# A change to a kernel

A Trainium2 kernel in raw Bass. Each change is traced through the code before it is run; then its result is given, and at the end why.

## The inputs

From the reference program:

~~~python
D_MODEL = 1024
BATCH = 1
SEQ = 512
DEPTH = 2
CHUNK = 64
N_META = 16
N_A = DEPTH // 2
N_B = DEPTH - N_A
D_FF = 2816
POOL_WINDOWS = (2, 4, 8, 16)
N_POOL_GROUPS = len(POOL_WINDOWS)
POOL_GROUP = D_MODEL // N_POOL_GROUPS
N_HEADS = 8
QK_NOPE = 64
QK_ROPE = 32
V_HEAD = 64
KV_RANK = 256
Q_RANK = 384
ROPE_THETA = 10000.0
Q_BLOCK = 128
EPS = 1e-6
DEPTH_2 = 1
HEAD_DIM = 64
W_ATTN = N_HEADS * HEAD_DIM
C_CONF = D_MODEL // 2
CONF_WIDTH = 31
C_SC = D_MODEL // 2
SC_WIDTH = 3
N_BRANCH = 3
D_FF_2 = ((8 * D_MODEL + 2) // 3 + 255) // 256 * 256
BLOCK_Q = 128
SPLIT_SIZES = (W_ATTN, W_ATTN, W_ATTN, C_CONF, C_CONF, C_SC, C_SC, C_SC, N_BRANCH * D_MODEL)
SPLIT_IDX = tuple(int(i) for i in np.cumsum(SPLIT_SIZES)[:-1])
N_IN = int(sum(SPLIT_SIZES))
_drawn_inputs = setup_inputs
def setup_inputs(seed=0):
    out = dict(first_inputs(seed))
    for name, value in second_inputs(seed + 1).items():
        if name != "x":
            out[name + "_2"] = value
    return out
def setup_inputs(seed=0):
    import zlib
    import numpy as np
    out = dict(_drawn_inputs(seed))
    spreads = {}
    factors = {'kv_in_norm': 3.573,
     'kv_latent_norm': 3.584,
     'q_latent_norm': 4.994,
     'q_norm_g_2': 7.58,
     'k_norm_g_2': 7.648,
     'conf_dw_b_2': 5.107,
     'conf_ln_g_2': 3.375,
     'conf_ln_b_2': 8.0,
     'gate_b_2': 8.0}
    for name, (base, spread) in spreads.items():
        noise = np.random.default_rng([zlib.crc32(name.encode()), seed]).standard_normal(out[name].shape)
        drawn = base * np.exp(spread * noise) if base else spread * noise
        out[name] = __import__('jax').numpy.asarray(drawn.astype(out[name].dtype))
    for name, factor in factors.items():
        out[name] = (out[name] * factor).astype(out[name].dtype)
    return out
~~~

## The kernel

This version passes the check below. Parts that the changes do not touch are left out, as marked.

~~~python
# ... lines 1 to 3 stand in the diff
from concourse import mybir
F32 = mybir.dt.float32
F32R = mybir.dt.float32r
ALU = mybir.AluOpType
ACT = mybir.ActivationFunctionType
AX_X = mybir.AxisListType.X
P = 128
D = 1024
KD = D // P
SEQ = 512
NT = SEQ // P
NMETA = 16
T1 = SEQ + NMETA
HALF = T1 // 2
CUT = SEQ // 2
XROW = {T1: 272, SEQ: SEQ // 2}
FF = 2816
PAIRS = (2, 3, 3, 3)
FMAX = 2 * max(PAIRS)
KP = KD // 2
NH, DN, DR, DV = 8, 64, 32, 64
# ... lines 25 to 32 left out
CW = 512
CT = CW // P
CONV, SCW = 31, 3
BRANCHES = (0, 2, 1)
RING = 5
# ... lines 38 to 43 stand in the diff
TURN = (3, 1, 2, 0)
POOL_W = (2, 4, 8, 16)
C_ID, C_NTRI, C_NONE, C_ONE, C_HEAD, C_MASK = (i * P for i in range(6))
C_MAIN = 6 * P
BAND = 2 * P
# ... lines 49 to 70 left out
    def at(self, eng, name):
        return self.value[eng, name] if self.known else 1
# ... lines 73 to 85 left out
    def __init__(self, stage, j, raw=None, add=None):
        self.stage, self.j, self.raw, self.add = stage, j, raw, add
def units():
# ... lines 89 to 93 left out
    def ffn(f):
        for part, pairs in enumerate(PAIRS):
            st = f"gu{f}{part}"
            for it in range(pairs):
                base, order = len(out), turns(part, it)
# ... lines 99 to 126 left out
U0 = {}
# ... lines 128 to 162 left out
LAST_BANKS = {("T", NH - 1, 2): 4, ("T", NH - 1, 3): 5, ("V", NH - 2, 0): 0}
PT_ROW, PT_HEAD = 3 * P, 13 * P
WO_AHEAD = 3
def mla_order():
    steps = [(h, i) for h in range(NH) for i in range(NT)]
    queries = {(0, 0): 2, (0, 1): 3, (1, 1): 4, (2, 1): 5, (3, 1): 6, (4, 1): 7}
    order = [("Q", 0, 0), ("Q", 1, 0)]
    for n, (hd, i) in enumerate(steps):
# ... lines 171 to 179 left out
        if i == 0 and hd >= 3 and hd % 2:
            order.append(("V", hd - 3, 0))
        if (hd, i) in queries:
            order.append(("Q", queries[hd, i], 0))
    last = NH - 1
    return order + [("p", last, 3), ("T", last, 1), ("W", 0, 0), ("T", last, 2),
                    ("T", last, 3), ("high", last, 0), ("W", 1, 0), ("V", last - 1, 0), ("o", last - 1, 0), ("W", 2, 0)]
# ... lines 187 to 197 stand in the diff
def program(nc, w, out, C):
    C.start()
    at = C.at
    ctx = ExitStack()
    with ctx:
# ... lines 203 to 206 left out
        def place(name, shape, dt=F32, at=None):
            size = int(np.prod(shape[1:])) * 4
            size = (size + 31) // 32 * 32
            if at is None:
                at = top[0]
                top[0] += size
                assert top[0] <= limit, (name, top[0], limit)
            return nc.alloc_sbuf_tensor_at(name, list(shape), dt, offset=at)
# ... lines 215 to 231 left out
        spH_at = top[0]
# ... lines 233 to 244 left out
        zs = zone(KD * SEQ * 4)
# ... lines 246 to 266 left out
        za = zx
# ... lines 268 to 290 left out
        prob = place("prob", [P, 4, T1], F32, z1 + 4 * T1 * 4)
        hbw = CONV - 1 + SEQ
        scw = SCW - 1 + SEQ
        zk = za + 2 * CT * SEQ * 4
        zc = zk + 2 * CT * SEQ * 4
# ... lines 296 to 311 stand in the diff
        hscale = place("hscale", [P, SEQ], F32R, z1 + 5 * T1 * 4)
        maskR = place("maskR", [P, 2, P], F32R, zs + (NT * CW + SEQ + tri[NT]) * 4)
        assert NT * CW + SEQ + tri[NT] + 2 * P <= KD * SEQ
        conv = place("conv", [P, CT, SEQ], F32, zc)
        hcr = place("hcr", [P, CT, SEQ], F32, zc + CT * SEQ * 4)
        q2 = place("q2", [P, CT, SEQ], F32, zk)
        k2 = place("k2", [P, CT, SEQ], F32, zk + CT * SEQ * 4)
        o2 = q2
        o2L = place("o2L", [P, CT, SEQ], F32R, zk)
        o2H = place("o2H", [P, CT, SEQ], F32R, zk + CT * SEQ * 4)
# ... lines 322 to 330 left out
        mgL = place("mgL", [P, KD - 2, SEQ], F32R, zc)
        mgL2 = place("mgL2", [P, 2, SEQ], F32R, zx + KD * SEQ * 8 + xbytes[SEQ])
        def merged_low(d):
            return mgL[:, d, :] if d < KD - 2 else mgL2[:, d - KD + 2, :]
        zt = place("zt", [P, NT + 1, D], F32, zx + 2 * xbytes[T1])
        bands = place("bands", [P, len(POOL_W), BAND], F32, zx + 2 * xbytes[T1] + FMAX * T1 * 8)
        zout = [(t, min(t + ZSTEP, T1)) for t in range(0, T1, ZSTEP)]
# ... lines 338 to 349 stand in the diff
        none_ = cst[:, C_NONE:C_NONE + P]
        ones = cst[:, C_ONE:C_ONE + P]
        hsum = cst[:, C_HEAD:C_HEAD + P]
        mask = cst[:, C_MASK:C_MASK + P]
        def pairs(ap):
# ... lines 355 to 361 stand in the diff
            at = hd % 3 * PT_HEAD + j * PT_ROW
            return pT[:, at + j * P:at + SEQ]
        def pt_column(hd, i):
            at = hd % 3 * PT_HEAD + i * P
            return pT[:, at:at + (i + 1) * PT_ROW].rearrange("p (j q) -> p j q", j=i + 1)[:, :, 0:P]
# ... lines 367 to 370 left out
        def flat(s):
            return ps[:, 2 * s:2 * s + 2, :].rearrange("p c n -> p (c n)")
        def f32(ap):
            return ap.bitcast(F32)
# ... lines 375 to 384 left out
        pe_done = sem("pe_done")
        dve_done = sem("dve_done")
        act_done = sem("act_done")
# ... lines 388 to 406 left out
        def _(sp):
            def load_x(k):
                sp.dma_start(h[:, k:k + 2, :], w["tokens"][:, k:k + 2, :]).then_inc(s_x[k // 2], 16)
            def load(src):
                r = next_load[0]
                next_load[0] += 1
                if r >= RAW:
                    for u in USERS[r - RAW]:
                        if UNITS[u].raw is None:
                            sp.wait_ge(dve_done, at("dve", f"sum:{u}"))
                        else:
                            sp.wait_ge(h_done, u + 1)
                            if u in BY_DVE:
                                sp.wait_ge(dve_done, at("dve", f"low:{u}"))
                            else:
                                sp.wait_ge(lo_in[u % RING], 16 * SLOT_ADDS[u])
# ... lines 423 to 428 left out
            def load_ffn(f):
                gate, up, down = ffn_weights(f)
                row = 0
                for part, n in enumerate(PAIRS):
                    for it in range(n):
                        c = (row + 2 * it) * P
                        pieces = (((gate, 0), (gate, 1), (up, 0), (up, 1)) if part == it == 0 else
                                  ((gate, 0), (up, 0), (up, 1), (gate, 1)))
                        for i, (wt, e) in enumerate(pieces):
                            load(kpart(wt, e * KP, KP, c, c + 2 * P))
                            if f == part == it == 0 and i < 3:
# ... lines 440 to 442 left out
                                else:
                                    sp.dma_start(cst[:, :], w["consts"]).then_inc(s_c, 16)
# ... lines 445 to 448 left out
            sp.dma_start(gains[:, :], w["gains"]).then_inc(s_g, 16)
            load_ffn(0)
            sp.dma_start(bands[:, :, :], w["bands"]).then_inc(s_b, 16)
# ... lines 452 to 456 left out
            sp.wait_ge(dve_done, at("dve", f"up:gu1{len(PAIRS) - 1}:{PAIRS[-1] - 1}"))
            sp.dma_start(tab[:, :, :], w["tables"]).then_inc(s_t, 16)
# ... lines 459 to 472 left out
            for e in range(4):
                load_pair(SEC["qk"[e // 2]] + 2 * (e % 2) * P)
                if e == 1:
                    sp.wait_ge(dve_done, at("dve", f"up:gu3{len(PAIRS) - 1}:{PAIRS[-1] - 1}"))
                    sp.dma_start(heads[0:HROWS, :], w["heads"]).then_inc(s_h, 16)
# ... lines 478 to 494 left out
            for k in range(KD - 1):
                sp.wait_ge(dve_done, at("dve", f"h:f4out:{k}"))
                sp.dma_start(out[k], x2[:, k, :]).then_inc(s_out, 16)
            for c, name in enumerate(("h:f4out:half", f"h:f4out:{KD - 1}")):
                half = slice(c * SEQ // 2, (c + 1) * SEQ // 2)
                sp.wait_ge(dve_done, at("dve", name))
                sp.dma_start(out[KD - 1][:, half], x2[:, KD - 1, half]).then_inc(s_out, 16)
            sp.wait_ge(s_out, 16 * (KD + 1))
        @block.gpsimd
        def _(pool):
            given = [0]
            def lows(upto):
                while given[0] < min(upto, NUNITS):
                    u = given[0]
                    given[0] += 1
                    if UNITS[u].raw is None or u in BY_DVE:
                        continue
                    pool.wait_ge(n_done, ADDS[u])
                    nc.gpsimd.dma_start(wL[:, u % RING, :], raw[:, UNITS[u].raw % RAW, :],
                                        accum_op=ALU.add).then_inc(lo_in[u % RING], 16)
# ... lines 515 to 521 stand in the diff
                C.tick("pe", name)
            def free(s):
                if owner[s]:
                    eng, ev = owner[s]
                    pe.wait_ge({"dve": dve_done, "act": act_done}[eng], at(eng, ev))
            def ahead(n):
                return TURN[(count[0] + n) % SLOTS]
            def group(name, reader=None, s=None):
                if s is None:
                    s = ahead(0)
                    count[0] += 1
                free(s)
                owner[s] = reader or ("dve", "rd:" + name)
                C.slot[name] = s
                return s
            def product(s, T, wcol, sl, rhs, start, stop):
                aH_, aL_ = rhs
                parts = [(0, CUT), (CUT, T1)] if T == T1 else [(0, T)]
                wh, wl = wH[:, sl, wcol:wcol + P], wL[:, sl, wcol:wcol + P]
# ... lines 541 to 547 stand in the diff
            def weights(u):
                if UNITS[u].raw is None or u in BY_DVE:
                    pe.wait_ge(dve_done, at("dve", f"low:{u}"))
                else:
                    pe.wait_ge(h_done, u + 1)
# ... lines 553 to 562 left out
            def stats(name, s, src, lhs, ev):
                pe.wait_ge(dve_done, at("dve", ev))
                for n, ap in enumerate(src):
                    T = ap.shape[1]
                    cuts = [(0, CUT), (CUT, T1)] if T == T1 else [(0, T)]
                    for c, (a, b) in enumerate(cuts):
                        to = CUT if T == T1 and c == 0 else 0
                        ins = nc.tensor.matmul(ps[:, 2 * s + c, to:to + b - a], lhs, ap[:, a:b],
                                               start=n == 0, stop=n == len(src) - 1,
                                               skip_group_check=True)
# ... lines 573 to 582 left out
            def first_iteration(f):
# ... lines 584 to 598 left out
                for p, only in runs:
# ... lines 600 to 603 left out
                    for j, k in ([(j, k) for k in range(KP) for j in range(2)] if p == "g1" else
# ... lines 605 to 607 left out
                        if what == "g" and j == 0:
                            pe.wait_ge(dve_done, at("dve", f"xp:f{f}:{4 * e + k}"))
# ... lines 610 to 612 left out
                        for q, (lhs, x) in enumerate(((wh, bH), (wh, bL), (wl, bH))):
                            for half in range(2):
                                ins = nc.tensor.matmul(ps[:, 2 * s + half, 0:TH], lhs, x[:, b + half, k, :],
                                                       start=e == k == q == 0,
                                                       stop=e == 1 and k == KP - 1 and q == 2,
                                                       skip_group_check=True)
# ... lines 619 to 622 left out
            def ffn(f):
# ... lines 624 to 628 left out
                for part, n in enumerate(PAIRS):
                    st = f"gu{f}{part}"
                    for it in range(n):
# ... lines 632 to 637 left out
                        for i, p in enumerate(turns(part, it)):
# ... lines 639 to 645 left out
                            elif p == 6:
                                s = x
                                pe.wait_ge(act_done, at("act", f"{st}:{it}:c1"))
                            elif p == 3:
                                s = y
                                pe.wait_ge(act_done, at("act", f"{st}:{it}:c5"))
# ... lines 652 to 816 left out
            def clear(b):
                if readers[b]:
                    eng, ev = readers[b]
                    pe.wait_ge({"dve": dve_done, "act": act_done}[eng], at(eng, ev))
# ... lines 821 to 843 left out
            for what, hd, i in mla_order():
# ... lines 845 to 848 left out
                if what == "Q":
# ... lines 850 to 852 left out
                    b0, _ = banks(f"uq:{hd}", ("dve", f"rd:uq:{hd}"))
                    for k in range(KQ):
                        if hd == 0:
                            pe.wait_ge(dve_done, at("dve", f"rd:dq:{k}"))
# ... lines 857 to 863 left out
                if what == "W":
                    if hd == 0:
                        pe.wait_ge(dve_done, at("dve", f"ol{NH - 4}"))
# ... lines 867 to 870 left out
                if what == "S":
                    b0, b1 = banks(name, ("act", f"mla:e{hd}:{i}"), 2 if w > BANK else 1)
                    if i == 0:
                        pe.wait_ge(act_done, at("act", f"kcat{hd}"))
                        pe.wait_ge(dve_done, at("dve", f"qcat{hd}"))
# ... lines 876 to 880 left out
                elif what == "T":
                    pe.wait_ge(dve_done, at("dve", f"mla:p{hd}:{i}"))
                    b0, _ = banks(name, ("act", f"mla:t{hd}:{i}"), 1, LAST_BANKS.get((what, hd, i)))
# ... lines 884 to 890 left out
                else:
                    pe.wait_ge(act_done, at("act", f"mla:t{hd + 1}:{NT - 1}"))
                    b0, _ = banks(name, ("dve", f"ol{hd}"), 1, LAST_BANKS.get((what, hd, i)))
                    for j in range(NT):
                        for e in range(2):
                            rows, cols = slice(e * DV, (e + 1) * DV), slice((hd + e) * DV, (hd + e + 1) * DV)
                            nc.tensor.matmul(b0[rows, j * P:], vreal[:, j, cols], pt_row(hd + e, j),
                                             start=j == 0, stop=False, skip_group_check=True)
                    pe.wait_ge(act_done, at("act", f"mla:h{hd + 1}"))
                    for e in range(2):
                        rows, cols = slice(e * DV, (e + 1) * DV), slice((hd + e) * DV, (hd + e + 1) * DV)
                        ins = nc.tensor.matmul(b0[rows, :], vmeta[:, cols], pmT[:, e, :],
                                               start=False, stop=True, skip_group_check=True)
                done(ins, name)
            pe.wait_ge(dve_done, at("dve", f"ol{NH - 2}"))
            for d in range(KD):
                if d >= WO_AHEAD:
                    group(f"wo:{d}", None, TURN[d % SLOTS])
                else:
                    owner[TURN[d]] = "dve", f"rd:wo:{d}"
# ... lines 911 to 919 stand in the diff
                for k in ks:
                    if kwait and f == 0:
                        pe.wait_ge(dve_done, at("dve", f"xl:{kwait}:{4 * e + k}"))
                    ins = product(s, SEQ, k * 2 * P + f * P, (u + e) % RING, xs(4 * e + k),
                                  e == 0 and k == 0, e == 1 and k == 3)
                if 3 not in ks:
                    return
                if e == 1:
                    done(ins, f"{stage}:{2 * n + f}")
                elif f == 1:
                    done(ins, f"{stage}:u{u}")
            def mpair(u, stage, n, kwait=None, stats_of=None):
                for e in range(2):
                    if e and stats_of is not None:
                        head_stats(stats_of)
                    for ks in ((range(3), [3]) if kwait and e else (range(4),)):
                        for f in range(2):
                            quarter(u, stage, n, e, f, kwait, ks)
            def head_stats(n):
                for f in range(2 * n, 2 * n + 2):
                    pe.wait_ge(dve_done, at("dve", f"sql:qk:{f}"))
                    for e, part in enumerate((sqH, sqL)):
                        ins = nc.tensor.matmul(ps[0:2 * NH, 1, :], maskR[:, 0, f * 2 * NH:(f + 1) * 2 * NH],
                                               part[:, f % 2, :], start=f == e == 0, stop=f == NH - 1 and e == 1,
                                               skip_group_check=True)
                    done(ins, f"st:qk:{f}")
            def head_scales(a, b):
                for f in range(a, b):
                    pe.wait_ge(dve_done, at("dve", "hr" if f < 3 else f"qkn{f - 3}"))
                    done(nc.tensor.matmul(ps[:, f % 3 * 2 + 3, :], headsR[0:HROWS, f * P:(f + 1) * P],
                                          hscale[0:HROWS, :], start=True, stop=True), f"hr:{f}")
            for n in range(4):
# ... lines 952 to 956 left out
                if n == 2:
                    s = group("rcol")
                    for t in range(NT):
                        ins = nc.tensor.matmul(ps[:, 2 * s, t:t + 1], rs[0:1, t * P:(t + 1) * P],
                                               ones[0:1, 0:1], start=t == 0, stop=t == NT - 1,
                                               skip_group_check=True)
# ... lines 963 to 965 left out
            for j in range(4):
                weights(U0["v"] + j)
                for t in range(NT):
# ... lines 969 to 975 left out
                    if j == 3:
                        done(ins, f"v:{t}")
                if j < 3:
                    done(ins, f"v:u{j}")
                if j == 0:
                    head_stats(3)
                if j == 1:
# ... lines 983 to 1018 stand in the diff
                elif what == "r":
                    sums(*at_)
                elif what == "o":
# ... lines 1022 to 1028 stand in the diff
                for p in range(4):
                    u = U0["br"] + (turn * 4 + p) * 3
                    mpair(u, f"gate{b}", p)
                    weights(u + 2)
                    for e in range(2):
                        s = group(f"y{b}:{2 * p + e}")
                        for k in range(CT):
                            if p == 0 and e == 0:
                                pe.wait_ge(dve_done, at("dve", f"{ready[b]}{k}"))
# ... lines 1038 to 1046 left out
            for p in range(4):
                u = U0["wo2"] + 2 * p
                sl = [group(f"wo2:{2 * p}"), group(f"wo2:{2 * p + 1}")]
                for e in range(2):
                    weights(u + e)
                    for f in range(2):
                        for k in range(4):
                            if p == 0 and f == 0:
                                pe.wait_ge(dve_done, at("dve", f"mgl{4 * e + k}"))
# ... lines 1056 to 1063 left out
        def _(act):
            def fn(ins, *names):
                ins.then_inc(act_done, 1)
                C.tick("act", *names)
            def on_dve(name):
                act.wait_ge(dve_done, at("dve", name))
            def on_pe(name):
                act.wait_ge(pe_done, at("pe", name))
            made, negated = [0], set()
            def negative(u, name=None):
# ... lines 1074 to 1080 left out
                nc.scalar.activation(wL[:, s, :], raw[:, r % RAW, :], ACT.Copy, scale=-1.0).then_inc(n_done, 1)
            def high(u, name=None):
# ... lines 1083 to 1089 left out
                if r is None:
                    on_dve(f"sum:{u}")
                    nc.scalar.activation(wH[:, s, :], wS[:, s, :], ACT.Copy).then_inc(h_done, 1)
# ... lines 1093 to 1095 left out
                nc.scalar.activation(wH[:, s, :], raw[:, r % RAW, :], ACT.Copy).then_inc(h_done, 1)
            def after(stage, j, name):
# ... lines 1098 to 1100 left out
            def prep(p, k, gain, T, squares=True):
# ... lines 1102 to 1106 left out
                if gain:
                    fn(nc.scalar.activation((xH0 if T == T1 else xH)[:, k, 0:T], src(p, k), ACT.Copy,
                                            scale=gcol(*gain, k)), f"xh:{p}:{k}")
            def rows(f, k):
# ... lines 1111 to 1115 left out
            def plain_block(f, k, gain):
                b = XI[(1, 2)[k // KP]]
                fn(nc.scalar.activation(blocks[f][0][:, b:b + 2, k % KP, :], rows(f, k), ACT.Copy,
                                        scale=gcol(*gain, k)), f"xph:f{f}:{k}")
            def scaled_block(f, k, gain):
                fn(nc.scalar.activation(u12s[f][:, k, :], rows(f, KP + k)[:, 1, :], ACT.Copy,
                                        scale=gcol(*gain, KP + k)), f"u:f{f}:{k}")
            def block5(f, k, gain):
                on_dve(f"d5:f{f}:{k}")
                fn(nc.scalar.activation(blocks[f][0][:, XI[5], k, :], d5s[f][:, k, :], ACT.Copy,
                                        scale=gcol(*gain, k)), f"x5h:f{f}:{k}")
            def block6(f, k):
                on_dve(f"t6:f{f}:{k}")
                fn(nc.scalar.activation(blocks[f][0][:, XI[6], k, :], sixes[f][:, k, :], ACT.Copy,
                                        scale=-1.0), f"x6h:f{f}:{k}")
            def block47(f, n):
                for k in range(KP):
                    on_dve(f"t{n}:f{f}:{k}")
                    fn(nc.scalar.activation(blocks[f][0][:, XI[n], k, :], mixes[f][:, k, :], ACT.Copy,
                                            scale=-1.0), f"x{n}h:f{f}:{k}")
# ... lines 1136 to 1326 left out
            for k in range(KKV):
                on_dve("ss:dkv:7")
                act.wait_ge(act_done, at("act", f"clat{k}"))
# ... lines 1330 to 1336 left out
            for k in range(KQ):
# ... lines 1338 to 1340 left out
                fn(nc.scalar.activation(cqH[:, k, 0:SEQ], slot(f"dq:{k}", SEQ), ACT.Copy,
                                        scale=gcol("q_latent_norm", k)), f"cqh:{k}")
# ... lines 1343 to 1355 left out
            def exponential(hd, i):
# ... lines 1357 to 1359 left out
                fn(nc.scalar.activation(t2[:, st, 0:w], scores(hd, i), ACT.Exp,
                                        bias=small[:, 4 * st:4 * st + 1],
                                        accum_out=small[:, 4 * st + 1:4 * st + 2]), f"mla:e{hd}:{i}")
            waiting = None
            for what, hd, i in mla_order() + [("end", 0, 0)]:
                s = C.slot.get(f"mla:{what}{hd}:{i}", 0)
                if waiting and what in ("S", "Q", "V", "end"):
# ... lines 1367 to 1400 left out
            for n in range(4):
# ... lines 1402 to 1407 left out
                for f in (2 * n, 2 * n + 1):
# ... lines 1409 to 1416 left out
                        on_pe(f"st:qk:{f - 2}")
                    fn(nc.scalar.activation(sq[:, f % 2, 0:SEQ], (q2, k2)[f // 4][:, f % 4, :], ACT.Square))
                    fn(nc.scalar.activation(sqH[:, f % 2, :], (q2, k2)[f // 4][:, f % 4, :], ACT.Square),
                       f"sq:qk:{f}")
            on_dve("var:qk")
# ... lines 1422 to 1467 stand in the diff
                        fn(nc.scalar.activation(m[:, x % 2, 0:SEQ], t2[:, x % 2, 0:SEQ], ACT.Sigmoid), f"sig:cf:{x}")
                    behind = None
                if what in ("cf", "sc"):
                    n, e, f = at_
                    if f == 1:
# ... lines 1473 to 1478 stand in the diff
                        on_dve(f"cm:{c}")
                        if c >= 2:
                            on_dve(f"ss:ln:{c - 2}")
                        fn(nc.scalar.activation(sq[:, c % 2, 0:SEQ], conv[:, c, :], ACT.Square), f"sq:ln:{c}")
                elif p == 2:
                    on_dve("rd:st:lnv")
                    fn(nc.scalar.activation(sd[:, 0:SEQ], var[:, 0:SEQ], ACT.Abs_reciprocal_sqrt), "sd:ln")
                elif p == 3:
                    for c in range(CT):
                        on_dve(f"ln:{c}")
                        fn(nc.scalar.activation(hbn[:, c % 2, 0:SEQ], lnt[:, c % 2, 0:SEQ], ACT.Silu,
                                                bias=gcol("conf_ln_b_2", c), scale=gcol("conf_ln_g_2", c)),
                           f"hbn{c}")
                        act.wait_ge(act_done, at("act", f"hbn{c}"))
                        fn(nc.scalar.activation(hbH[:, c, :], hbn[:, c % 2, 0:SEQ], ACT.Copy), f"hbh{c}")
            for turn, b in enumerate(BRANCHES):
                for p in range(4):
# ... lines 1496 to 1498 left out
                    for e in range(2):
                        d = 2 * p + e
                        on_dve(f"rd:gate{b}:{d}")
                        fn(nc.scalar.activation(t2[:, e, 0:SEQ], t1[:, e, 0:SEQ], ACT.Sigmoid,
                                                bias=gcol("gate_b_2", b * KD + d)), f"sig{b}:{d}")
# ... lines 1504 to 1525 left out
        def _(dve):
            V = nc.vector
            def do(ins, *names):
                ins.then_inc(dve_done, 1)
                C.tick("dve", *names)
            def own(name=None):
                dve.wait_ge(dve_done, at("dve", name) if name else C.here("dve"))
            def on_act(name):
                dve.wait_ge(act_done, at("act", name))
            def on_pe(name):
                dve.wait_ge(pe_done, at("pe", name))
# ... lines 1537 to 1549 left out
            def sums(u, name=None):
                if u >= NUNITS or UNITS[u].raw is not None:
                    return
                if name:
                    on_pe(name)
                a, b = UNITS[u].add
                for what, i in (a, b):
                    if what == "raw":
                        dve.wait_ge(raw_in[i % RAW], landed(i))
                    else:
                        own(f"sum:{i}")
                a, b = (raw[:, i % RAW, :] if what == "raw" else wS[:, i % RING, :] for what, i in (a, b))
                do(V.tensor_tensor(wS[:, u % RING, :], a, b, ALU.add), f"sum:{u}")
# ... lines 1563 to 1573 left out
            def after(stage, j, name):
                sums(U0[stage] + j + RING, name)
                lows(U0[stage] + j + RING)
            def rows(f, k):
# ... lines 1578 to 1961 left out
            def query(hd):
                on_pe(f"uq:{hd}")
                do(V.tensor_tensor(qcat[:, hd, 0:SEQ], ps[:, C.slot.get(f"uq:{hd}", 0), :], ss[:, 0:SEQ], ALU.mult),
                   f"rd:uq:{hd}", f"qcat{hd}")
# ... lines 1966 to 1969 left out
            order = mla_order()
# ... lines 1971 to 2051 left out
            hrows = slice(0, 2 * NH)
            on_pe(f"st:qk:{NH - 1}")
            do(V.tensor_scalar(var[hrows, 0:SEQ], ps[hrows, 1, :], 1.0 / DV, EPS, ALU.mult, ALU.add), "var:qk")
            rsqrt(rl[hrows, 0:SEQ], var[hrows, 0:SEQ], sd[hrows, 0:SEQ], "sd:qk")
            own()
            do(V.tensor_copy(hscale[hrows, :], rl[hrows, 0:SEQ]))
            own()
# ... lines 2059 to 2065 stand in the diff
                    t = (q2, k2)[f // 4][:, f % 4, :]
                    do(V.scalar_tensor_tensor(t, t, gcol(("q_norm_g_2", "k_norm_g_2")[f // 4], 0),
                                              ps[:, f % 3 * 2 + 3, :], ALU.mult, ALU.mult), f"qkn{f}")
            own()
            do(V.tensor_tensor(rs2[:, 0:SEQ], rs[:, 0:SEQ], rs[:, 0:SEQ], ALU.mult))
            head_norm(0, 6)
            C.also("dve", "qz0")
# ... lines 2073 to 2105 left out
            def sc(n):
# ... lines 2107 to 2119 left out
                if part == 1:
                    for tap in range(SCW):
                        for e in range(2):
# ... lines 2123 to 2126 left out
                            else:
                                do(V.scalar_tensor_tensor(m[:, e, 0:SEQ], xc[:, e, tap:tap + SEQ], wt,
                                                          m[:, e, 0:SEQ], ALU.mult, ALU.add))
                        own()
                elif part == 2:
                    for e in range(2):
# ... lines 2133 to 2165 stand in the diff
                if behind:
                    if behind[0] == "cf" and behind[1] % 2:
# ... lines 2168 to 2180 stand in the diff
                            wait_taps = 0
                    else:
# ... lines 2183 to 2188 stand in the diff
                    for c in range(CT):
                        do(V.scalar_tensor_tensor(conv[:, c, :], slot("st:mean", SEQ), -1.0 / CW, conv[:, c, :],
                                                  ALU.mult, ALU.add),
                           *([f"cm:{c}"] + (["rd:st:mean"] if c == CT - 1 else [])))
                    for c in range(CT):
                        add_square("ln", c, SEQ)
                elif p == 2:
# ... lines 2196 to 2292 left out
def _layout(inputs):
    a = {n: np.ascontiguousarray(v) for n, v in inputs.items()}
    gains = []
    for n, (_, k) in GAIN.items():
        v = a.pop(n).reshape(-1)
        gains.append(np.tile(v, k * P // v.size).reshape(k, P).T)
# ... lines 2299 to 2303 left out
    head = np.concatenate([np.arange(DN), DN + rope, DN + half])
# ... lines 2305 to 2322 left out
~~~

## The check

Each version is built for the chip and then run in the instruction-level simulator with its race detector on. The run must end, and the outputs must be finite and agree with the reference within bounds. A version can fail by a data race, a semaphore race, a deadlock, NaN or inf, wrong values, a read of memory that it has not written, or a refusal by the build. The simulator fills memory that was never written with NaN and refuses most reads of bytes that still belong to an earlier tile.

## Change 1, to the kernel above

~~~diff
--- before.py
+++ after.py
@@ -1,3 +1,4 @@
+import itertools
 from contextlib import ExitStack
 import numpy as np
 import concourse.bass as bass
@@ -38,6 +39,7 @@
 RAW = 6
 UW = 1024
 SLOTS = 4
+BESIDE = (0, 2, 2.5)
 WARM = 13
 BANK = 512
 NEG = -1.0e30
@@ -187,11 +189,11 @@
 def blend_order():
     quarters = [(st, n, e, f) for st, pairs in (("cf", 4), ("sc", 6)) for n in range(pairs)
                 for e in range(2) for f in range(2)]
-    after = {"z": 3, "r": 1, "o": 1}
-    order = [quarters.pop(0)]
-    for hd in range(NH):
+    after = {"z": 6, "r": 2, "o": 2}
+    order = [quarters.pop(0), quarters.pop(0)]
+    for pair in range(NH // 2):
         for what, n in after.items():
-            order.append((what, hd))
+            order.append((what, pair))
             order += quarters[:n]
             del quarters[:n]
     return order + quarters
@@ -296,16 +298,19 @@
         hb = place("hb", [P, CT, hbw], F32, za + (2 * CT * SEQ - CT * hbw) * 4)
         xc = place("xc", [P, 2, scw], F32, z1 + 6 * T1 * 4)
         tri = [sum(SEQ - i * P for i in range(j)) for j in range(NT + 1)]
-        spls = place("spls", [P, tri[NT]], F32, za)
-        splL = place("splL", [P, tri[NT]], F32R, za)
-        splH = place("splH", [P, tri[NT]], F32R, spH_at)
-        sumR = place("sumR", [P, 2, P], F32R, spH_at + tri[NT] * 4)
-        assert tri[NT] + 2 * P <= 3 * T1
-        assert CT * hbw + tri[NT] <= 2 * CT * SEQ
+        own_at = {"AB": zs + NT * CW * 4, "E": zs + (NT * CW + 2 * SEQ) * 4, "CD": spH_at}
+        high_at = {"AB": za, "E": za + 2 * SEQ * 4, "CD": zc + (CT + 2) * SEQ * 4}
+        width = {x: SEQ if x == "E" else 2 * SEQ for x in own_at}
+        spls = {x: place(f"spl{x}", [P, width[x]], F32, at) for x, at in own_at.items()}
+        splL = {x: place(f"splL{x}", [P, width[x]], F32R, at) for x, at in own_at.items()}
+        splH = {x: place(f"splH{x}", [P, width[x]], F32R, at) for x, at in high_at.items()}
+        attns = {x: place(f"attn{x}", [P, width[x]], F32, at) for x, at in high_at.items()}
+        sumR = place("sumR", [P, 2, P], F32R, spH_at + 2 * SEQ * 4)
+        assert 2 * SEQ + 2 * P <= 3 * T1
+        assert CT * hbw + 3 * SEQ <= 2 * CT * SEQ
+        assert 3 * SEQ <= SEQ + tri[NT]
         assert CT * SEQ <= 2 * CT * SEQ - 2 * hbw
         v2 = place("v2", [P, NT, CW], F32, zs)
-        qpad = place("qpad", [P, SEQ], F32, zs + NT * CW * 4)
-        attns = place("attns", [P, tri[NT]], F32, zs + (NT * CW + SEQ) * 4)
         heads = place("heads", [P, 2 * NH * DV], F32, zs + (NT * CW + SEQ) * 4)
         headsR = place("headsR", [P, 2 * NH * DV], F32R, zs + (NT * CW + SEQ) * 4)
         sqH, sqL = (place(n, [P, 2, SEQ], F32R, a) for n, a in (("sqH", z1), ("sqL", z1 + 2 * T1 * 4)))
@@ -338,12 +343,19 @@
         ztok = [slice(a, a + P) for a in (max(0, min(t - POOL_W[-1], T1 - P)) for t, _ in zout)]
         assert len(ztok) == NT + 1
         pvar, psd, prs = (small[:, 16 + i * NH:16 + i * NH + NT + 1] for i in range(3))
-        def spl(j):
-            return spls[:, tri[j]:tri[j + 1]]
-        def spl_parts(j):
-            return [t[:, tri[j]:tri[j + 1]] for t in (splH, splL)]
-        def attn(j):
-            return attns[:, tri[j]:tri[j + 1]]
+        pieces = ("CD", "E", "AB")
+        bank_of = {"AB": 6, "CD": 2, "E": 1}
+        def place_of(e, j):
+            n = SEQ - j * P
+            return {0: "AB", 1: "CD", 2: "E", 3: "CD"}[j], {0: e * SEQ, 1: e * SEQ, 2: e * 2 * P, 3: e * SEQ + 3 * P}[j], n
+        def cut(tiles, e, j):
+            x, a, n = place_of(e, j)
+            return tiles[x][:, a:a + n]
+        def whole(x):
+            return ps[:, bank_of[x]:bank_of[x] + width[x] // SEQ, :].rearrange("p b n -> p (b n)")
+        def z_of(e, j):
+            x, a, n = place_of(e, j)
+            return ps[:, bank_of[x] + a // SEQ, a % SEQ:a % SEQ + n]
         ps = ctx.enter_context(nc.psum_tensor("ps", [P, 2 * SLOTS, BANK], F32))
         ident = cst[:, C_ID:C_ID + P]
         ntri = cst[:, C_NTRI:C_NTRI + P]
@@ -355,7 +367,7 @@
             return ap.rearrange("p (c n) -> p c n", c=2)
         def slot(name, T):
             s = C.slot.get(name, 0)
-            return flat(s)[:, CUT:CUT + T] if T == T1 else ps[:, 2 * s, 0:T]
+            return flat(s)[:, CUT:CUT + T] if T == T1 else ps[:, int(2 * s), 0:T]
         def halves(s, T):
             return ps[:, 2 * s:2 * s + 2, 0:T // 2]
         def pt_row(hd, j):
@@ -515,7 +527,7 @@
             lows(NUNITS)
         @block.tensor
         def _(pe):
-            owner = [None] * SLOTS
+            owner = {s: None for s in (*range(SLOTS), *BESIDE)}
             count = [0]
             def done(ins, name):
                 ins.then_inc(pe_done, 1)
@@ -541,7 +553,7 @@
                 for n, (lhs, r) in enumerate(((wh, aH_), (wh, aL_), (wl, aH_))):
                     for c, (a, b) in enumerate(parts):
                         to = CUT if T == T1 and c == 0 else 0
-                        ins = nc.tensor.matmul(ps[:, 2 * s + c, to:to + b - a], lhs, r[:, a:b],
+                        ins = nc.tensor.matmul(ps[:, int(2 * s) + c, to:to + b - a], lhs, r[:, a:b],
                                                start=start and n == 0, stop=stop and n == 2,
                                                skip_group_check=True)
                 return ins
@@ -911,9 +923,9 @@
                 done(wo_part(d, range(NH // 2 - 1 if d < WO_AHEAD else 0, NH // 2)), f"wo:{d}")
             count[0] = 0
             ffn(3)
-            def quarter(u, stage, n, e, f, kwait=None, ks=range(4)):
+            def quarter(u, stage, n, e, f, kwait=None, ks=range(4), s=None):
                 if e == 0:
-                    group(f"{stage}:{2 * n + f}")
+                    group(f"{stage}:{2 * n + f}", None, s)
                 if f == 0:
                     weights(u + e)
                 s = C.slot[f"{stage}:{2 * n + f}"]
@@ -983,36 +995,60 @@
                     pe.wait_ge(act_done, at("act", "heads"))
                 if j:
                     head_scales(3 * j - 3, min(3 * j, NH))
-            def logits(hd):
-                pe.wait_ge(act_done, at("act", f"qpad{hd}"))
-                if hd == 0:
+            def logits(p):
+                if p == 0:
+                    pe.wait_ge(act_done, at("act", "masks"))
                     pe.wait_ge(dve_done, at("dve", f"qkn{NH - 1}"))
-                if hd:
-                    pe.wait_ge(dve_done, at("dve", f"rd:o2:{hd - 1}"))
-                for j in reversed(range(NT)):
-                    b = ps[:, 2 * j + 1, :]
-                    n = SEQ - j * P
-                    nc.tensor.matmul(b[:, 0:n], k2[:, hd // 2, j * P:(j + 1) * P], qpad[:, j * P:],
-                                     start=True, stop=False, skip_group_check=True)
-                    done(nc.tensor.matmul(b[:, 0:P], maskR[:, 0, :], maskR[:, 1, :], start=False, stop=False,
-                                          skip_group_check=True), f"z{hd}:{j}")
-            def sums(hd):
-                for j in reversed(range(NT)):
-                    b = ps[:, 2 * j + 1, :]
-                    pe.wait_ge(dve_done, at("dve", f"spl{hd}:{j}"))
-                    for i in range(j, NT):
-                        for e, t in enumerate(spl_parts(i)):
-                            ins = nc.tensor.matmul(b[:, (i - j) * P:SEQ - j * P], sumR[:, int(i > j), :], t,
-                                                   start=False, stop=i == NT - 1 and e == 1,
-                                                   skip_group_check=True)
-                    done(ins, f"r{hd}:{j}")
-            def values(hd):
-                b = ps[:, 2 * NT - 1, :]
-                for j in reversed(range(NT)):
-                    pe.wait_ge(act_done, at("act", f"a{hd}:{j}"))
-                    ins = nc.tensor.matmul(b[:, j * P:], v2[:, j, hd // 2 * P:(hd // 2 + 1) * P], attn(j),
-                                           start=j == NT - 1, stop=j == 0, skip_group_check=True)
-                done(ins, f"o2:{hd}")
+                    pe.wait_ge(dve_done, at("dve", f"rd:v:{NT - 1}"))
+                else:
+                    pe.wait_ge(dve_done, at("dve", f"rd:o2:{p - 1}"))
+                for e, j in ((0, 1), (1, 1), (0, 2), (1, 3), (0, 3), (1, 2), (0, 0), (1, 0)):
+                    rows = slice(e * DV, (e + 1) * DV)
+                    nc.tensor.matmul(z_of(e, j), k2[rows, p, j * P:(j + 1) * P], q2[rows, p, j * P:],
+                                     start=j < 2 or (e, j) == (0, 2), stop=False, skip_group_check=True)
+                twice = maskR[:, 1:2, :].broadcast_to([P, 2, P])
+                for c in range(2):
+                    both = ps[:, bank_of["CD"] + c, :].rearrange("p (a b) -> p a b", a=4)[:, 0:4:3, :]
+                    ins = nc.tensor.matmul(both, maskR[:, 0, :], twice, start=False, stop=False, skip_group_check=True)
+                done(ins, f"z{p}:CD")
+                done(nc.tensor.matmul(pairs(ps[:, bank_of["E"], :])[:, :, 0:P], maskR[:, 0, :], twice,
+                                      start=False, stop=False, skip_group_check=True), f"z{p}:E")
+                for e in range(2):
+                    ins = nc.tensor.matmul(z_of(e, 0)[:, 0:P], maskR[:, 0, :], maskR[:, 1, :],
+                                           start=False, stop=False, skip_group_check=True)
+                done(ins, f"z{p}:AB")
+            def sums(p):
+                def add(out, later, of, last=False):
+                    for t, tiles in enumerate((splH, splL)):
+                        ins = nc.tensor.matmul(out, sumR[:, later, :], of(tiles), start=False, stop=last and t == 1,
+                                               skip_group_check=True)
+                    return ins
+                def one(e, j, i):
+                    return add(z_of(e, j)[:, (i - j) * P:], int(i > j), lambda tiles: cut(tiles, e, i), i == NT - 1)
+                pe.wait_ge(dve_done, at("dve", f"spl{p}:CD"))
+                for e in range(2):
+                    one(e, 3, 3)
+                pe.wait_ge(dve_done, at("dve", f"spl{p}:E"))
+                add(ps[:, bank_of["E"], :], 0, lambda tiles: tiles["E"][:, :])
+                add(pairs(ps[:, bank_of["E"], :])[:, :, P:], 1, lambda tiles: pairs(tiles["CD"][:, :])[:, :, 3 * P:], True)
+                for e in range(2):
+                    for i in range(1, NT):
+                        one(e, 1, i)
+                pe.wait_ge(dve_done, at("dve", f"spl{p}:AB"))
+                for e in range(2):
+                    for i in range(NT):
+                        ins = one(e, 0, i)
+                done(ins, f"r{p}")
+            def values(p):
+                for x, js in (("CD", (3, 1)), ("E", (2,)), ("AB", (0,))):
+                    pe.wait_ge(act_done, at("act", f"a{p}:{x}"))
+                    for j in js:
+                        for e in range(2):
+                            rows, head = slice(e * DV, (e + 1) * DV), slice((2 * p + e) * DV, (2 * p + e + 1) * DV)
+                            ins = nc.tensor.matmul(ps[rows, bank_of["E"], j * P:], v2[:, j, head], cut(attns, e, j),
+                                                   start=j == NT - 1, stop=j == 0, skip_group_check=True)
+                done(ins, f"o2:{p}")
+            taken = itertools.cycle(BESIDE)
             for what, *at_ in blend_order():
                 if what == "z":
                     logits(*at_)
@@ -1022,7 +1058,7 @@
                     values(*at_)
                 else:
                     n, e, f = at_
-                    quarter(U0[what] + 2 * n, what, n, e, f)
+                    quarter(U0[what] + 2 * n, what, n, e, f, s=None if e else next(taken))
             inner = ((o2H, o2L), (hbH, hbL), (hcH, hcL))
             ready = ("o2l", "hbl", "hcl")
             for turn, b in enumerate(BRANCHES):
@@ -1422,46 +1458,43 @@
             fn(nc.scalar.activation(sd[0:2 * NH, 0:SEQ], var[0:2 * NH, 0:SEQ], ACT.Abs_reciprocal_sqrt), "sd:qk")
             for j in range(4):
                 after("v", j, f"v:u{j}" if j < 3 else "v:3")
-            def query(hd):
-                on_dve(f"qz{hd}")
-                if hd == 0:
-                    fn(nc.scalar.activation(maskR[:, 0, :], ident, ACT.Copy))
-                    fn(nc.scalar.activation(maskR[:, 1, :], mask, ACT.Copy))
-                    fn(nc.scalar.activation(sumR[:, 0, :], ntri, ACT.Copy))
-                    fn(nc.scalar.activation(sumR[:, 1, :], none_, ACT.Copy))
-                r = slice(hd % 2 * DV, hd % 2 * DV + DV)
-                fn(nc.scalar.activation(qpad[r, :], q2[r, hd // 2, :], ACT.Copy), f"qpad{hd}")
-            def softplus(hd):
-                for j in reversed(range(NT)):
-                    on_pe(f"z{hd}:{j}")
-                    fn(nc.scalar.activation(spl(j), ps[:, 2 * j + 1, 0:SEQ - j * P], ACT.Abs), f"abs{hd}:{j}")
-                for j in reversed(range(NT)):
-                    act.wait_ge(act_done, at("act", f"abs{hd}:{j}"))
-                    fn(nc.scalar.activation(spl(j), spl(j), ACT.Exp, scale=-1.0), f"exp{hd}:{j}")
-                for j in reversed(range(NT)):
-                    act.wait_ge(act_done, at("act", f"exp{hd}:{j}"))
-                    fn(nc.scalar.activation(spl(j), spl(j), ACT.Ln, bias=ones[:, 0:1]), f"ln{hd}:{j}")
-                for j in reversed(range(NT)):
-                    on_dve(f"sp{hd}:{j}")
-                    fn(nc.scalar.activation(spl_parts(j)[0], spl(j), ACT.Copy), f"sph{hd}:{j}")
-            query(0)
+            def masks():
+                on_dve("qz0")
+                fn(nc.scalar.activation(maskR[:, 0, :], ident, ACT.Copy))
+                fn(nc.scalar.activation(maskR[:, 1, :], mask, ACT.Copy))
+                fn(nc.scalar.activation(sumR[:, 0, :], ntri, ACT.Copy))
+                fn(nc.scalar.activation(sumR[:, 1, :], none_, ACT.Copy), "masks")
+            def softplus(p):
+                for x in pieces:
+                    on_pe(f"z{p}:{x}")
+                    fn(nc.scalar.activation(spls[x][:, :], whole(x), ACT.Abs), f"abs{p}:{x}")
+                for x in pieces:
+                    act.wait_ge(act_done, at("act", f"abs{p}:{x}"))
+                    fn(nc.scalar.activation(spls[x][:, :], spls[x][:, :], ACT.Exp, scale=-1.0), f"exp{p}:{x}")
+                for x in pieces:
+                    act.wait_ge(act_done, at("act", f"exp{p}:{x}"))
+                    fn(nc.scalar.activation(spls[x][:, :], spls[x][:, :], ACT.Ln, bias=ones[:, 0:1]), f"ln{p}:{x}")
+            def softplus_high(p):
+                for x in pieces:
+                    on_dve(f"sp{p}:{x}")
+                    fn(nc.scalar.activation(splH[x][:, :], spls[x][:, :], ACT.Copy), f"sph{p}:{x}")
+            masks()
+            pair = since_z = 0
+            started = False
             behind = None
             order = blend_order() + [("end",)]
             for (what, *at_), (following, *_) in zip(order, order[1:] + [("end",)]):
                 if what == "z":
-                    softplus(*at_)
+                    pair, = at_
+                    since_z, started = 0, True
+                    softplus(pair)
                 elif what == "r":
-                    hd, = at_
-                    for j in reversed(range(NT)):
-                        on_pe(f"r{hd}:{j}")
-                        fn(nc.scalar.activation(attn(j), ps[:, 2 * j + 1, 0:SEQ - j * P], ACT.Exp), f"a{hd}:{j}")
+                    on_pe(f"r{pair}")
+                    for x in ("E", "CD", "AB"):
+                        fn(nc.scalar.activation(attns[x][:, :], whole(x), ACT.Exp), f"a{pair}:{x}")
                 elif what == "o":
-                    hd, = at_
-                    if hd + 1 < NH:
-                        query(hd + 1)
-                    if hd % 2:
-                        on_dve(f"rd:o2:{hd}")
-                        fn(nc.scalar.activation(o2H[:, hd // 2, :], o2[:, hd // 2, :], ACT.Copy), f"o2h{hd // 2}")
+                    on_dve(f"rd:o2:{pair}")
+                    fn(nc.scalar.activation(o2H[:, pair, :], o2[:, pair, :], ACT.Copy), f"o2h{pair}")
                 if behind is not None and following != "r":
                     for x in (behind, behind + 1):
                         on_dve(f"rd:cf:{x}")
@@ -1473,6 +1506,9 @@
                         after(what, 2 * n + e, f"{what}:{2 * n + 1}" if e else f"{what}:u{U0[what] + 2 * n}")
                     if what == "cf" and n % 2 and e == f == 1:
                         behind = 2 * n
+                    since_z += 1
+                    if since_z == 3 and started:
+                        softplus_high(pair)
             def layer_norm(p):
                 if p == 1:
                     for c in range(CT):
@@ -2059,7 +2095,6 @@
             do(V.tensor_tensor(hscale[4 * NH:HROWS, :], rl[hrows, 0:SEQ], f32(hscale[hrows, :]), ALU.subtract), "hr")
             do(V.memset(hb[:, :, 0:CONV - 1], 0.0))
             do(V.memset(xc[:, :, 0:SCW - 1], 0.0))
-            do(V.memset(qpad[DV:P, :], 0.0))
             def head_norm(a, b):
                 for f in range(a, b):
                     on_pe(f"hr:{f}")
@@ -2133,33 +2168,19 @@
                         do(V.tensor_tensor(hcr[:, 2 * p + e, :], t1[:, e, 0:SEQ], m[:, e, 0:SEQ], ALU.mult),
                            f"hcr{2 * p + e}")
             ahead = {"z": 2, "r": 4, "o": 4}
-            since = "z"
+            since = "o"
             behind = None
             gates = None
-            hd = 0
+            pair = since_z = wait_taps = 0
             order = blend_order() + [("end",)]
-            head = wait_taps = 0
-            for (what, *at_), (following, *coming) in zip(order, order[1:] + [("end",)]):
+            for (what, *at_), (following, *_) in zip(order, order[1:] + [("end",)]):
                 since = what if what in ahead else since
-                if following == "r":
-                    head, = coming
-                    for j in reversed(range(NT)):
-                        on_act(f"ln{head}:{j}")
-                        do(V.scalar_tensor_tensor(spl(j), ps[:, 2 * j + 1, 0:SEQ - j * P], 0.0, spl(j),
-                                                  ALU.max, ALU.add), f"sp{head}:{j}")
-                    for j in reversed(range(NT)):
-                        on_act(f"sph{head}:{j}")
-                        high_, low_ = spl_parts(j)
-                        do(V.tensor_tensor(low_, spl(j), f32(high_), ALU.subtract), f"spl{head}:{j}")
-                if what == "r":
-                    hd, = at_
+                if what == "z":
+                    pair, = at_
+                    since_z = 0
                 elif what == "o":
-                    hd, = at_
-                    r = slice(hd % 2 * DV, hd % 2 * DV + DV)
-                    on_pe(f"o2:{hd}")
-                    do(V.tensor_copy(o2[r, hd // 2, :], ps[r, 2 * NT - 1, :]), f"rd:o2:{hd}")
-                    if hd + 1 < NH:
-                        do(V.memset(qpad[r, :], 0.0), f"qz{hd + 1}")
+                    on_pe(f"o2:{pair}")
+                    do(V.tensor_copy(o2[:, pair, :], ps[:, bank_of["E"], :]), f"rd:o2:{pair}")
                 if gates is not None and what == ("o" if gates == 1 else "r"):
                     gated(gates)
                     gates = None
@@ -2168,13 +2189,13 @@
                         gates = behind[1]
                     (cf if behind[0] == "cf" else sc)(behind[1])
                     behind = None
-                if what == "z" and hd % 2 == 0 and hd or what == "end":
-                    c = hd // 2 - 1 if what == "z" else CT - 1
+                if what == "z" and pair or what == "end":
+                    c = pair - 1 if what == "z" else CT - 1
                     on_act(f"o2h{c}")
                     do(V.tensor_tensor(o2L[:, c, :], o2[:, c, :], f32(o2H[:, c, :]), ALU.subtract), f"o2l{c}")
                 if what in ("cf", "sc"):
                     n, e, f = at_
-                    if since == "z" and hd == NH - 2:
+                    if since == "z" and pair == NH // 2 - 1:
                         wait_taps += ahead[since]
                         if following == "r":
                             taps(wait_taps)
@@ -2183,6 +2204,17 @@
                         taps(ahead[since])
                     if e == f == 1:
                         behind = (what, n)
+                    since_z += 1
+                    if since_z == 2 and since == "z":
+                        for x in pieces:
+                            on_act(f"ln{pair}:{x}")
+                            do(V.scalar_tensor_tensor(spls[x][:, :], whole(x), 0.0, spls[x][:, :], ALU.max, ALU.add),
+                               f"sp{pair}:{x}")
+                    elif since_z == 4 and since == "z":
+                        for x in pieces:
+                            on_act(f"sph{pair}:{x}")
+                            do(V.tensor_tensor(splL[x][:, :], spls[x][:, :], f32(splH[x][:, :]), ALU.subtract),
+                               f"spl{pair}:{x}")
             def layer_norm(p):
                 if p == 1:
                     on_pe("st:mean")
~~~

### Trace

1. Hunks in order.
 - Import of `itertools`; `BESIDE = (0, 2, 2.5)`.
 - `blend_order`: four head pairs, with 6, 2, 2 quarters after z, r, o.
 - Tiles: `spls`, `splL` in `own_at`, `splH`, `attns` in `high_at`, `sumR` moved, `qpad` gone.
 - Helpers `place_of`, `cut`, `whole`, `z_of`; banks AB 6-7, CD 2-3, E 1.
 - `slot`, `owner`, `product`, `quarter` accept slot 2.5.
 - PE `logits`, `sums`, `values` per pair, plus `taken`.
 - ACT `masks`, `softplus`, `softplus_high`, exps, `o2h`.
 - DVE: qpad memset gone; sp/spl at `since_z` 2 and 4; whole-tile o2 copy; o2L per pair.

2. Order. There are 16 + 24 = 40 quarters. The list is q0 q1 z0 q2-q7 r0 q8 q9 o0 q10 q11 z1 q12-q17 r1 q18 q19 o1, then z2 q22-q27, and last z3 q32-q37 r3 q38 q39 o3 with none after it. Every quarter is placed once.

3. Slots. `int(2 * s)` gives banks 0, 4, 5, disjoint from 1, 2, 3, 6, 7. `taken` gives n=0: 0, 2; n=1: 2.5, 0; n=2: 2, 2.5. Does first use of bank 5 meet an unread `hr:7` (7 % 3 * 2 + 3 = 5), since `owner[2.5]` is None? It is first used at q4, after `logits(0)` waited for `qkn7`. That wait closes it.

4. First z banks. Banks 2 and 6 held v results; `logits(0)` waits `rd:v:3`. The v reading lines are left out. Banks 3 and 7 held hr:6 and hr:5, covered by `qkn7`. Bank 1 held the head statistics, read by `var:qk` earlier on DVE.

5. Zero regions. (0,1) starts bank 2, (1,1) bank 3, (0,2) bank 1, (0,0) bank 6, (1,0) bank 7. Then (1,3), (0,3), (1,2) have `start=False` and touch columns 384-511 or 256-511, whose bits the start cleared and nobody set, so they overwrite. CD is 384 + 128 columns per bank, E is 256 + 256, AB 512 + 512: `whole(x)` reads no unwritten column.

6. Row tiles. e=0 contracts rows 0-63 and e=1 rows 64-127. The Trainium skill's PSUM page says TensorE writes from different row tiles into one bank and quadrant at once collide. Bank sequence: 2, 3, 1, 3, 2, 1, 6, 7. Neighbours always differ in bank. Bank 3 is used twice by e=1 and bank 2 twice by e=0. The only crossing is bank 1: (0,2), then (1,3), then (0,3) on the same row tile as (0,2), then (1,2). (0,3) must stream behind (0,2) before (1,2), since matmuls start and complete in program order. No semaphore separates them; some doubt remains.

7. Masks. `[:, 0:4:3, :]` picks blocks 0 and 3 of a CD bank, the diagonal blocks of j=1 and j=3; E picks columns 0-127 of each half. Each output is [128, 2, 128], matching `twice`. A source step of 0 only reads.

8. Sums. j=3 gets i=3. E gets i=2 over the bank and i=3 in `[:, :, P:]` from CD columns 384-511. j=1 gets i=1..3, j=0 gets i=0..3. The offset (i-j)*P leaves SEQ-i*P columns, the length of `cut(tiles, e, i)`. For j=1, i=2: 256 against 256. The terms equal the old ones.

9. Values. Output rows e*64, bank 1. Start at j=3 covers quadrants of those rows only, so the two heads are independent. j=1 overwrites columns 128-383 and adds from 384; j=2 and j=0 add or overwrite correctly. Is bank 1 still being read by the exp? ACT does E first and PE waits `a{p}:CD`, a later count, so E is complete.

10. SBUF sums in floats. zs: v2 0-2047, AB 2048-3071, E 3072-3583, maskR 3840-4095. `headsR` is 2560-3583; its last reader hr:7 precedes z0 on PE, and ACT waits z0 before Abs. za: AB high 0-1023, E high 1024-1535, hb from 4096 - 2168 = 1928. spH: CD 0-1023, sumR 1024-1279 of 1584. Earlier tenants of spH are left out; `masks` waits `qz0`, as the old copies did.

11. CD high lies at zc + 3072..4095, which is `hcr` tiles 2 and 3. Does DVE write them while PE reads attn CD? Those tiles come with n=5, whose `behind` is set at q39 and handled in item o3, after `on_pe("o2:3")`. That wait closes it. Tiles 0, 1 occupy 2048-3071.

12. Reuse over pairs. Abs of p+1 writes over splL, read by PE sums; ACT waited `r{p}`. sph of p+1 writes over attn of p; it waits sp, which waits ln, which waits z of p+1, issued after values of p. `o2[:, p]` overwrites q2 tile p, last read by z p; o2H[:, p] overwrites k2 tile p likewise. `logits(p+1)` waits `rd:o2:p`, and banks 2, 3, 6, 7 were released by the wait for `a{p}:AB`.

13. Same-engine and cross-engine chain: ACT ln -> DVE sp (on_act ln) -> ACT sph (on_dve sp) -> DVE spl (on_act sph) -> PE. Each read has its wait. sp reads the z banks before PE sums write them, because spl follows sp on DVE.

14. Deadlock with three slots. q5 needs rd:cf:0, given by DVE in item q4, after sp at q3, which needs ACT ln from z0. spl at q5 needs sph from ACT at q4. q9 takes 2.5 and needs rd:cf:2, given by DVE in r0, which needs only PE q7. q17 takes slot 0 and needs rd:cf:6, given at q16. q25 needs rd:sc:2, given at q24. No wait points forward.

15. Gates and taps. n=1: ACT sigmoid in r0 after DVE `cf(1)` in r0; `gated(1)` in o0, before `cf(2)` in z1. n=3: q16, `gated(3)` at r1, before `sc(0)` at o1. Tap allowance after gated(1) is 8 + 28 + 28 + 20 = 84; the old order gives 4 + 70 + 10 = 84.

16. After the blend. `count` no longer advances by 20, a multiple of 4, so slots match. Owners of slots 1 and 3 are stale, but PE already waited `a3:AB`, which covers CD. Slot 2 uses bank 4 under its own owner.

17. Weighing. The riskiest new access is the bank 1 pair (0,2), (1,2), closed by (0,3) between them and in-order matmuls. Left-out cf/sc readers and spH tenants are the remaining uncertainty. The printed lines show no fault, so a pass is forecast.

Verdict before the run: it passes the check (chance of passing: 80 in 100).

### Result

The version failed with a data race.

~~~text
PsumBankConflict: PSUM bank conflict (core 0): PE WRITE(ps) and the earlier PE WRITE(ps) both use PSUM bank 1, partitions 0-31, and nothing orders them: the earlier instruction is PE instruction #11857 and engine PE is only synchronized with PE instructions through #11830. PSUM collision: two Tensor Engine matmuls from different row tiles (stationary operands at SBUF partitions 0 and 64, tiling mode 64x128) write the same PSUM bank quadrant (partitions 0-127 and 0-127) without ordering. The PE array runs different row tiles of one tiling mode concurrently; on trn2 this is NRT error 1004 (PSUM_COLLISION) at 4 or more fp32 columns per matmul and silently wrong sums at 1-2 columns.
Prior Instruction I-15687 :  PE Matmult out=[dt.float32@ps_set+512:[[4096, 128], [1, 256]]] in=[dt.float32@q2_136_set+256:[[2048, 64], [1, 256]], dt.float32@k2_137_set+256:[[2048, 64], [1, 128]]] start_tensor_calc=True stop_tensor_calc=False tile_size=(64, 128) tile_position=(0, 0) 
Current Instruction I-15690 :  PE Matmult out=[dt.float32@ps_set+768:[[4096, 128], [1, 256]]] in=[dt.float32@q2_136_set+131328:[[2048, 64], [1, 256]], dt.float32@k2_137_set+131328:[[2048, 64], [1, 128]]] start_tensor_calc=False stop_tensor_calc=False tile_size=(64, 128) tile_position=(64, 0) 
~~~

## Trying a fix

Step 6 found it: prior I-15687 is (0,2), row tile 0, `ps`+512; current I-15690 is (1,2), row tile 64, `ps`+768; both are in bank 1. The intervening (0,3) synchronizes neither. A PE wait on (0,2)'s completion must precede (1,2); other z banks keep one row tile each.

~~~diff
--- before.py
+++ after.py
@@ -1005,6 +1005,10 @@
                 for e, j in ((0, 1), (1, 1), (0, 2), (1, 3), (0, 3), (1, 2), (0, 0), (1, 0)):
                     rows = slice(e * DV, (e + 1) * DV)
-                    nc.tensor.matmul(z_of(e, j), k2[rows, p, j * P:(j + 1) * P], q2[rows, p, j * P:],
-                                     start=j < 2 or (e, j) == (0, 2), stop=False, skip_group_check=True)
+                    if (e, j) == (1, 2):
+                        pe.wait_ge(pe_done, at("pe", f"z{p}:first"))
+                    ins = nc.tensor.matmul(z_of(e, j), k2[rows, p, j * P:(j + 1) * P], q2[rows, p, j * P:],
+                                           start=j < 2 or (e, j) == (0, 2), stop=False, skip_group_check=True)
+                    if (e, j) == (0, 2):
+                        done(ins, f"z{p}:first")
                 twice = maskR[:, 1:2, :].broadcast_to([P, 2, P])
                 for c in range(2):
~~~

The increment sits on (0,2) itself and precedes the wait in PE order, so the two bank 1 writes become ordered without a deadlock. Four counts are added to `pe_done`, and `at` renumbers every named wait. Flags and values stay the same. What remains is a second fault hidden behind this early stop, such as the full-row mask matmuls following the half-row tiles, or left-out tenants of the SBUF zones. A pass is more likely. Chance of passing: 80 in 100.

The patched version passed the check.

The pass confirms that the wait closes the reported pair and that no second fault shows in this check; the patched version was not run on a chip. The patch cures the fault. It gives up only the possible overlap of (0,2) with (1,2) and what PE issues after it. "`at` renumbers every named wait" is too wide: `value[eng, name]` is kept per engine, so only PE names ticked after the first new count move.

## Why change 1 failed

The Trainium skill's PSUM page gives the rule: different row tiles must not access one bank at the same time, and software must synchronize them. Disjoint columns do not help. Before the change, `logits` took all 128 partitions of `k2` and of the zero-padded `qpad`, so no two row tiles met there.

The hazard is a chip hazard. Another matmul on the first row tile, (0,3), is issued between the two, and no chip run shows whether this pair would in fact overlap.

The trace in hindsight. Step 6 found the exact pair and closed it wrongly: "(0,3) must stream behind (0,2) before (1,2), since matmuls start and complete in program order." It took ordered starts and ordered ends as proof that two matmuls do not overlap. The Trainium skill's TensorE page says both things at once: matmuls complete in program order, and different row tiles run concurrently, with starts about 4 ns apart. Program order is therefore no separation. Nor is (0,3), though it uses the row tile of (0,2): the drain of one matmul overlaps the fill of the next, so (0,3) can start, and (1,2) behind it, before (0,2) has finished writing.

The printed loop over (e, j) contained no `pe.wait_ge` and no `done`, which showed before the run that nothing ordered the two writes. "Neighbours always differ in bank" was true but was no test, because the rule is not limited to adjacent instructions.

Step 17 named the same access as the riskiest and rested on the same argument. Step 6's bank list and its count of one crossing, in bank 1, hold. The patched version adds an ordering for that crossing alone and passes.

To carry over. When a change contracts over fewer than 128 partitions at different start partitions, list each PSUM bank with the row tiles that write it, and require a completion wait or an explicit drain wherever two different row tiles of one tiling mode meet in one bank and quadrant. Disjoint columns, program order or an unrelated matmul between them do not count as that wait.
